# A change to a kernel

A Trainium2 kernel in raw Bass. Each change is traced through the code before it is run; then its result is given, and at the end why.

## The inputs

From the reference program:

~~~python
D_MODEL = 1024
BATCH = 1
SEQ = 1024
DEPTH = 1
GRID_W = 64
CTX_LEN = 256
RET_HEADS = 4
RET_DV = D_MODEL // (2 * RET_HEADS)
RET_DK = RET_DV // 2
HG_HEADS = 4
HG_DV = D_MODEL // (2 * HG_HEADS)
HG_DK = HG_DV
RET_QK_W = RET_HEADS * RET_DK
RET_V_W = RET_HEADS * RET_DV
HG_K_W = HG_HEADS * HG_DK
HG_V_W = HG_HEADS * HG_DV
PROJ_WIDTHS = (RET_QK_W, RET_QK_W, RET_V_W, RET_V_W, HG_K_W, HG_K_W, HG_K_W, HG_V_W, HG_V_W)
PROJ_W = sum(PROJ_WIDTHS)
CHUNK = 64
ROPE_BASE = 10000.0
EPS = 1e-6
N_EXPERTS = 32
TOP_K = 4
D_FF = D_MODEL
SWIGLU_LIMIT = 7.0
SWIGLU_ALPHA = 1.702
MOE_BLOCK = 128
kernel_name = "hybrid_retention_hgrn2_moe_dit"
_drawn_inputs = setup_inputs
def setup_inputs(seed: int = 0) -> dict:
    key = jax.random.key(seed)
    ks = jax.random.split(key, 20)
    f32 = jnp.float32
    sd = D_MODEL ** -0.5
    nrm = lambda k, s: jax.random.normal(k, s, f32)
    return {
        "x": nrm(ks[0], (BATCH, SEQ, D_MODEL)),
        "c": nrm(ks[1], (BATCH, D_MODEL)),
        "ctx": nrm(ks[2], (BATCH, CTX_LEN, D_MODEL)),
        "c_ctx": nrm(ks[3], (D_MODEL,)),
        "w_ada": nrm(ks[4], (DEPTH, D_MODEL, 6 * D_MODEL)) * sd,
        "b_ada": nrm(ks[5], (DEPTH, 6 * D_MODEL)) * 0.02,
        "norm_mix_w": 1.0 + 0.02 * nrm(ks[6], (DEPTH, D_MODEL)),
        "norm_ffn_w": 1.0 + 0.02 * nrm(ks[7], (DEPTH, D_MODEL)),
        "w_in": nrm(ks[8], (DEPTH, D_MODEL, PROJ_W)) * sd,
        "w_out": nrm(ks[9], (DEPTH, D_MODEL, D_MODEL)) * sd,
        "hg_lb": nrm(ks[10], (DEPTH + 1, 2, HG_K_W)) * 0.5,
        "hg_norm_w": 1.0 + 0.02 * nrm(ks[11], (DEPTH, HG_DV)),
        "router_w": nrm(ks[12], (DEPTH, D_MODEL, N_EXPERTS)) * sd,
        "router_b": nrm(ks[13], (DEPTH, N_EXPERTS)) * 0.01,
        "w1": nrm(ks[14], (DEPTH, N_EXPERTS, D_MODEL, 2 * D_FF)) * sd,
        "b1": nrm(ks[15], (DEPTH, N_EXPERTS, 2 * D_FF)) * 0.02,
        "w2": nrm(ks[16], (DEPTH, N_EXPERTS, D_FF, D_MODEL)) * (D_FF ** -0.5),
        "b2": nrm(ks[17], (DEPTH, N_EXPERTS, D_MODEL)) * 0.02,
        "norm_final_w": 1.0 + 0.02 * nrm(ks[18], (D_MODEL,)),
    }
def setup_inputs(seed=0):
    import zlib
    import numpy as np
    out = dict(_drawn_inputs(seed))
    spreads = {}
    factors = {'hg_lb': 2.714,
     'hg_norm_w': 2.982,
     'router_b': 2.855,
     'b1': 6.587,
     'b2': 8.0,
     'norm_final_w': 2.874}
    for name, (base, spread) in spreads.items():
        noise = np.random.default_rng([zlib.crc32(name.encode()), seed]).standard_normal(out[name].shape)
        drawn = base * np.exp(spread * noise) if base else spread * noise
        out[name] = jnp.asarray(drawn.astype(out[name].dtype))
    for name, factor in factors.items():
        out[name] = (out[name] * factor).astype(out[name].dtype)
    return out
~~~

## The kernel

This version passes the check below. Parts that the changes do not touch are left out, as marked.

~~~python
from contextlib import ExitStack
from itertools import accumulate
import numpy as np
import concourse.bass as bass
from concourse import mybir
F32 = mybir.dt.float32
F32R = mybir.dt.float32r
U32 = mybir.dt.uint32
I32 = mybir.dt.int32
ALU = mybir.AluOpType
ACT = mybir.ActivationFunctionType
AX = mybir.AxisListType
P = 128
D = 1024
KT = D // P
CTX, SEQ = 256, 1024
CT, LT = CTX // P, SEQ // P
# ... lines 18 to 23 left out
NE = 32
TOPK = 4
EPS = 1e-6
CAP = 256
LIMIT = 7.0
PARTS = SEQ // CAP
UNITS = NE + TOPK * SEQ // CAP
# ... lines 31 to 38 left out
def constants():
# ... lines 40 to 55 left out
    out["retcols"] = col.transpose(1, 0, 2).astype(f)
    row = np.stack([np.stack([gf[i] ** (p + 1), gb[i] ** (P - p)]) for i in h], 1).astype(f)
    out["retrows"] = np.broadcast_to(row.reshape(1, -1), (RDK, row.size)).copy()
    out["far_mask"] = ((s == q) | (s // 32 != q // 32)).astype(f)
    r, c = p[:, None] % 32, np.arange(32)[None, :]
    out["near_masks"] = np.stack([(r // (2 * hl) == c // (2 * hl)) & (r // hl != c // hl) for hl in FINE], 1).astype(f).reshape(P, -1)
    out["scanmask"] = np.tile((np.arange(SEQ // 2) % P != 0).astype(f)[None], (P, 1))
# ... lines 63 to 68 stand in the diff
    e, part = np.arange(NE)[:, None], CAP * np.arange(PARTS)[None]
    out["unit_ids"] = np.concatenate([0 * e + np.arange(UNITS)[None], e, 0 * e + part, e * SEQ + part], 1).astype(f)
    return out
def alone(engine, passed):
    engine.sem_inc(passed, 1)
class Steps:
    def __init__(self, engine, sem, base=0):
        self.engine, self.sem, self.base, self.n = engine, sem, base, 0
# ... lines 77 to 80 left out
    def wait(self, n=None):
# ... lines 82 to 88 left out
    def sb(self, name, shape, dt=F32):
        return self.ctx.enter_context(self.nc.sbuf_tensor(name, shape, dt))
    def sb_twice(self, name, shape):
        at = -(-self.nc.sbuf_base // 32) * 32
# ... lines 93 to 96 left out
    def sem(self, name):
        self.sems.append(self.sem_ctx.enter_context(self.nc.semaphore(name)))
        return self.sems[-1]
# ... lines 100 to 289 left out
    at = h * P + (O_ZF, O_ZB, O_HQ)[i]
# ... lines 291 to 294 left out
def hgrn2(nc, m, dram, keep):
    with ExitStack() as ctx:
# ... lines 297 to 310 left out
        at = lambda name, size, offset, dt=F32R: nc.alloc_sbuf_tensor_at(name, [P, size], dt, offset=offset)
# ... lines 312 to 333 left out
        first_at = nc.sbuf_base
# ... lines 335 to 371 left out
        tb = [t.ps("h_tb"), po]
# ... lines 373 to 377 left out
        S = {x: t.sem("h_" + x) for x in names}
        v_out = [t.sem(f"h_v_out{i}") for i in range(4)]
# ... lines 380 to 418 left out
        def tiles(x):
# ... lines 420 to 973 left out
        def _(v):
# ... lines 975 to 1049 left out
            def states(h, d):
# ... lines 1051 to 1059 left out
                first, order = (0, range(LT - 1)) if d == 0 else (LT - 1, range(LT - 1, 0, -1))
# ... lines 1061 to 1167 left out
def project_retention(nc, m, dram, keep):
    with ExitStack() as ctx:
# ... lines 1170 to 1184 left out
        S = {x: t.sem("p_" + x) for x in names}
# ... lines 1186 to 1227 left out
        def _(pe):
            def keep_warm(n):
                for _ in range(n):
                    pe.matmul(prow[:, 0:P], keep["ident"][:], keep["ident"][:], start=True, stop=True)
# ... lines 1232 to 1331 left out
def retention(nc, m, dram, keep):
    with ExitStack() as ctx:
# ... lines 1334 to 1346 left out
        tb = [t.ps(f"r_tb{i}") for i in range(2)]
# ... lines 1348 to 1352 left out
        S = {x: t.sem("r_" + x) for x in names}
        o = keep["ret_o"]
        ident = keep["ident"]
        both = lambda h: rqk[:, CT:, h * P:(h + 1) * P]
# ... lines 1357 to 1365 left out
        def _(pe):
# ... lines 1367 to 1400 left out
            def keep_warm(bank, n):
                for _ in range(n):
                    pe.matmul(bank[:, 0:P], ident[:], ident[:], start=True, stop=True)
# ... lines 1404 to 1494 left out
        def _(v):
            c = Steps(v, S["dve"])
            def states(h):
# ... lines 1498 to 1513 left out
                v.sem_inc(S["states_ready"], 1)
# ... lines 1515 to 1534 left out
def route(nc, m, dram, keep):
    with ExitStack() as ctx:
# ... lines 1537 to 1543 left out
        earlier = t.sb("o_earlier", [P, P])
        tokens = t.sb("o_tokens", [P, LT])
        experts = t.sb("o_experts", [P, NE])
# ... lines 1547 to 1554 stand in the diff
        eps = t.sb("o_eps", [P, 1])
        warm = t.sb("o_warm", [P, 1])
        vv = [t.sb(f"o_v{j}", [P, D]) for j in range(2)]
# ... lines 1558 to 1560 left out
        top = t.sb("o_top", [P, LT, 8])
# ... lines 1562 to 1569 left out
        gate_of = t.sb("o_gate_of", [P, NE])
# ... lines 1571 to 1573 left out
        sel = t.sb("o_sel", [P, LT, NE])
        seen = t.sb("o_seen", [P, LT + 1, NE])
        place = t.sb("o_place", [P, LT, NE])
# ... lines 1577 to 1580 left out
        units = t.sb("o_units", [NE, 4, UNITS])
        mine = t.sb("o_mine", [NE, PARTS, UNITS])
        iota = t.sb("o_iota", [NE, UNITS + 1 + 2 * PARTS])
        tb = [t.ps(f"o_tb{i}") for i in range(2)]
        py = [t.ps(f"o_py{j}", [P, 2, 512]) for j in range(2)]
        small, pb = t.ps("o_small"), t.ps("o_pb")
# ... lines 1587 to 1597 stand in the diff
        x_in = [t.sem(f"o_x_in{j}") for j in range(XS)]
        ident = keep["ident"]
        b2raw, g2rows = x[XS - 2], x[XS - 1]
        b1rows = part[:, 0:4 * P].rearrange("p (t q) -> p t q", t=4)
        raw, wlo, whi = keep["slots"], keep["slots_r"], keep["whi"]
# ... lines 1603 to 1609 stand in the diff
                if i >= XS:
                    sp.wait_ge(sum_out[i % XS], 16 * (i // XS))
                sp.dma_start(x[i % XS][:], dram["x"][0][i * P:(i + 1) * P, :]).then_inc(x_in[i % XS], 16)
            for n, dst in enumerate((g1, shift, scale)):
                sp.dma_start(dst[:], dram["ada_rows"][:, n * D:(n + 1) * D].to_broadcast((P, D))).then_inc(S["const_in"], 16)
            sp.dma_start(fw[:], dram["norm_ffn_w"].to_broadcast((P, D))).then_inc(S["const_in"], 16)
            for i in range(2):
                load(i)
            sp.dma_start(rw[:], dram["router_w"][0].rearrange("(k p) e -> p k e", p=P)).then_inc(S["rw_in"], 16)
            sp.dma_start(rb[:], dram["router_b"].to_broadcast((P, NE))).then_inc(S["const_in"], 16)
# ... lines 1620 to 1625 stand in the diff
            for i in range(4):
                sp.dma_start(b2raw[i * NE:(i + 1) * NE, :], dram["b2"][0]).then_inc(S["b2_in"], 16)
            sp.dma_start(g2rows[:], dram["ada_rows"][:, 3 * D:].to_broadcast((P, D))).then_inc(S["b2_in"], 16)
# ... lines 1629 to 1631 left out
            def store_sum(i):
                sp.wait_ge(S["sum_ready"], i + 1)
                sp.dma_start(dram["sum"][i * P:(i + 1) * P, :], x[i % XS][:]).then_inc(sum_out[i % XS], 16)
            for i in range(LT):
                sp.wait_ge(S["v_ready"], i + 1)
                sp.dma_start(dram["v_rows"][i * P:(i + 1) * P, :], vv[i % 2][:]).then_inc(v_out[i % 2], 16)
                if i == 0:
                    sp.wait_ge(S["b2_ready"], 1)
# ... lines 1640 to 1645 left out
            sp.wait_ge(S["y_done"], LT + 1)
# ... lines 1647 to 1652 left out
            for j in range(2):
                sp.wait_ge(v_out[j], 16 * LT // 2)
# ... lines 1655 to 1657 left out
        def _(pe):
            def turn_merged(i):
                if i == 0:
                    pe.wait_ge(keep["hg_in"], 16)
                pe.wait_ge(S["vT_ready"], 2 * max(0, i - 2))
# ... lines 1663 to 1668 left out
            def project_out(i):
                if i >= 2:
                    pe.wait_ge(S["h_ready"], i - 1)
                for k in range(KT):
# ... lines 1673 to 1678 left out
                    if i == 0 and k % 2 == 0:
                        pe.wait_ge(S["wlo_made"], k // 2 + 1)
# ... lines 1681 to 1686 left out
                mm.then_inc(S["y_done"], 1)
            def project_last(i):
                pe.wait_ge(S["h_ready"], i - 1)
                for n in range(2):
# ... lines 1691 to 1702 left out
                    mm.then_inc(S["y_done"], 1)
            def logits(i):
# ... lines 1705 to 1712 left out
                for k in range(KT):
                    if k % 4 == 0:
                        pe.wait_ge(S["vT_ready"], 2 * i + k // 4 + 1)
# ... lines 1716 to 1722 left out
            def last_rows(i):
                pe.wait_ge(S["gates_low"], 2 * i + 2)
                pe.wait_ge(S["h_ready"], LT)
                if i == LT - 1:
                    pe.wait_ge(S["sum_ready"], LT - 2)
                for n in range(2):
                    pe.matmul(rows_bank(i)[:, n, :], gT[i % 2][:], b2rows[:, n * 512:(n + 1) * 512], start=True, stop=True).then_inc(S["shared_done"], 1)
            def turn_gates(i):
                pe.wait_ge(S["gates_ready"], i + 1)
                pe.wait_ge(S["sum_ready"], min(i, LT - 3))
                pe.transpose(pg(i), gates4[i % 2][:].rearrange("p g e -> p (g e)"), ident[:]).then_inc(S["gates_turned"], 1)
            def shared_rows(i, n):
                if n == 0:
                    pe.wait_ge(S["gates_low"], 2 * i + 2)
                    if i == 0:
                        pe.wait_ge(S["b2_ready"], 1)
                pe.wait_ge(S["sum_part"], i)
                pe.wait_ge(S["sum_ready"], i)
# ... lines 1741 to 1746 stand in the diff
            keep_warm(12, 1)
            turn_merged(0)
            for i in range(LT):
                if i + 1 < LT:
                    if i == 0:
                        keep_warm(14, 1)
# ... lines 1753 to 1757 left out
                if i == 0:
                    pe.wait_ge(S["rw_in"], 16)
                    pe.wait_ge(S["late_in"], 16)
                    pe.wait_ge(S["set"], 2)
# ... lines 1762 to 1766 left out
            keep_warm(7)
            places(LT - 2)
            last_rows(LT - 3)
# ... lines 1770 to 1781 stand in the diff
            last_rows(LT - 1)
# ... lines 1783 to 1791 stand in the diff
                for n in range(2):
                    act.wait_ge(S["m_turned"], 2 * i + n + 1)
                    act.activation(mhi[i % 2][:, 4 * n:4 * n + 4, :], tb[n][:].rearrange("p (k n) -> p k n", k=4), ACT.Copy).then_inc(S["mhi_ready"], 1)
# ... lines 1795 to 1804 left out
            def turned_rows(i):
                for n in range(2):
                    act.wait_ge(S["v_turned"], 2 * i + n + 1)
                    act.wait_ge(S["logits_done"], i)
                    act.activation(vT[:, 4 * n:4 * n + 4, :], tb[n][:].rearrange("p (k n) -> p k n", k=4), ACT.Copy).then_inc(S["vT_ready"], 1)
            act.wait_ge(S["set"], 3)
            for j in range(SLOTS):
                act.wait_ge(keep["w_out_in"][j], 16)
                act.activation(whi[j][:], raw[j][:], ACT.Copy).then_inc(S["whi_made"], 1)
                if j == 0:
                    high_rows(0)
            def high_gates(i):
                act.wait_ge(S["gates_turned"], i + 1)
                act.wait_ge(S["shared_done"], 2 * max(0, i - 1))
                act.activation(gT[i % 2][:], pg(i), ACT.Copy).then_inc(S["gates_high"], 1)
            for i in range(LT):
# ... lines 1821 to 1828 left out
                if i == 2:
                    act.wait_ge(S["b2_scaled"], 1)
                    act.activation(b2rows[:], b2raw[:], ACT.Copy).then_inc(S["b2_high"], 1)
# ... lines 1832 to 1845 left out
            act.wait_ge(S["y_done"], LT + 1)
# ... lines 1847 to 1851 left out
        def _(v):
            c = Steps(v, S["dve"])
            def low_rows(i):
                for n in range(2):
                    v.wait_ge(S["mhi_ready"], 2 * i + n + 1)
                    at = (slice(None), slice(4 * n, 4 * n + 4), slice(None))
                    v.tensor_tensor(mlo[i % 2][at], tb[n][:].rearrange("p (k n) -> p k n", k=4), mhi[i % 2][at].bitcast(F32), ALU.subtract).then_inc(S["mlo_ready"], 1)
            def residual(i):
                h = x[i % XS]
                v.wait_ge(S["y_done"], i + 1)
# ... lines 1862 to 1866 left out
            def residual_last(i):
# ... lines 1868 to 1870 left out
                for n in range(2):
                    at = slice(n * 512, (n + 1) * 512)
                    v.wait_ge(S["y_done"], i + n + 1)
# ... lines 1874 to 1879 left out
            def normed(i):
# ... lines 1881 to 1883 left out
                if i >= 2:
                    v.wait_ge(v_out[i % 2], 16 * (i // 2))
# ... lines 1886 to 1888 left out
            def choose(i):
                v.wait_ge(S["logits_done"], i + 1)
                v.tensor_tensor(lg[:, i, :], pl[:, 0:NE], rb[:], ALU.add).then_inc(S["lg_ready"], 1)
# ... lines 1892 to 1894 left out
                v.tensor_tensor(ex[:, i, :], top[:, i, 0:TOPK], top[:, i, 0:1].to_broadcast((P, TOPK)), ALU.subtract).then_inc(S["top_ready"], 1)
# ... lines 1896 to 1899 left out
                v.tensor_reduce(sel[:, i, :], hot[i % 2][:].rearrange("p k e -> p e k"), AX.X, ALU.add).then_inc(S["sel_ready"], 1)
                v.wait_ge(S["sel_ready"], i + 1)
                v.wait_ge(S["seen_ready"], i + 1)
                v.tensor_tensor(seen[:, i + 1, :], seen[:, i, :], sel[:, i, :], ALU.add).then_inc(S["seen_ready"], 1)
# ... lines 1904 to 1913 left out
                v.tensor_scalar(pairs[:, i, :, 1], ex[:, i, :], den[:, i:i + 1], None, ALU.mult).then_inc(S["pairs_ready"], 1)
            def gates_by_expert(i):
# ... lines 1916 to 1921 stand in the diff
            def low_gates(i):
                v.wait_ge(S["gates_high"], i + 1)
                for at in (NE, 3 * NE):
                    v.tensor_tensor(gT[i % 2][at:at + NE], pg(i)[at:at + NE], gT[i % 2][at:at + NE].bitcast(F32), ALU.subtract).then_inc(S["gates_low"], 1)
            def add_shared(i, n):
                at = slice(n * 512, (n + 1) * 512)
                v.wait_ge(S["shared_done"], 2 * i + n + 1)
# ... lines 1929 to 1931 left out
                v.tensor_tensor(x[i % XS][:, at], pb[:], x[i % XS][:, at], ALU.add).then_inc(S["sum_ready" if n else "sum_part"], 1)
            def add_last(i):
                v.wait_ge(S["shared_done"], 2 * i + 2)
                v.wait_ge(S["squared"], i + 1)
                v.wait_ge(S["v_ready"], i + 1)
                v.tensor_tensor(x[i % XS][:], rows_bank(i)[:].rearrange("p a n -> p (a n)"), x[i % XS][:], ALU.add).then_inc(S["sum_ready"], 1)
            v.memset(ones[:], 1.0).then_inc(S["set"], 1)
            v.memset(seen[:, 0, :], 0.0).then_inc(S["seen_ready"], 1)
            v.memset(den[:], 0.0).then_inc(S["set"], 1)
            v.memset(eps[:], EPS).then_inc(S["set"], 1)
            v.memset(yo[:], 0.0).then_inc(S["zeroed"], 1)
            for j in range(SLOTS):
                v.wait_ge(S["whi_made"], j + 1)
                v.tensor_tensor(wlo[j][:], raw[j][:], whi[j][:].bitcast(F32), ALU.subtract).then_inc(S["wlo_made"], 1)
                if j == 0:
                    low_rows(0)
            v.wait_ge(S["const_in"], 16 * NCONST)
# ... lines 1949 to 1951 left out
            for i in range(LT):
# ... lines 1953 to 1969 left out
                if i == 1:
                    v.wait_ge(S["b2_in"], 16 * 5)
                    v.tensor_tensor(b2raw[:], b2raw[:], g2rows[:], ALU.mult).then_inc(S["b2_scaled"], 1)
                if i == 2:
                    v.wait_ge(S["b2_high"], 1)
                    v.wait_ge(S["b2_scaled"], 1)
                    v.tensor_tensor(b2rows[2 * NE:], b2raw[2 * NE:], b2rows[2 * NE:].bitcast(F32), ALU.subtract).then_inc(S["b2_ready"], 1)
                    v.wait_ge(S["bias_high"], 1)
                    rows = slice(NE, 2 * NE)
                    v.tensor_tensor(bias[rows], yo[rows].rearrange("p b n -> p (b n)"), bias[rows].bitcast(F32), ALU.subtract).then_inc(S["bias_ready"], 1)
# ... lines 1980 to 1992 left out
            ids = iota[:, UNITS:UNITS + 1]
            begin, begin_all = iota[:, UNITS + 1:UNITS + 1 + PARTS], iota[:, UNITS + 1 + PARTS:]
            v.wait_ge(S["counted"], 1)
            c.link(v.tensor_copy(cnt[:, 0:1], pl[0:NE, 0:1]))
            c.link(v.tensor_tensor(more[:, 1, :], cnt[:, 0:1].to_broadcast((NE, PARTS)), begin, ALU.subtract))
# ... lines 1998 to 2003 stand in the diff
            v.wait_ge(S["counted"], 2)
            c.link(v.tensor_copy(cnt[:, 1:2], pl[0:NE, 0:1]))
            c.link(v.tensor_tensor(more[:, 2, :], cnt[:, 1:2].to_broadcast((NE, PARTS)), iota[:, 0:PARTS], ALU.add))
            for j in range(PARTS):
                c.did(v.tensor_scalar(mine[:, j, :], iota[:, 0:UNITS], more[:, 2, j:j + 1], more[:, 0, j:j + 1], ALU.is_equal, ALU.mult))
# ... lines 2009 to 2011 left out
            c.did(v.tensor_scalar(units[:, 2, :], iota[:, 0:UNITS], 0.0, n_parts[:], ALU.is_equal, ALU.mult))
# ... lines 2013 to 2015 left out
                c.did(v.scalar_tensor_tensor(units[:, 1, :], mine[:, j, :], more[:, 1, j:j + 1], units[:, 1, :], ALU.mult, ALU.add))
                c.link(v.scalar_tensor_tensor(units[:, 3, :], mine[:, j, :], begin_all[:, j:j + 1], units[:, 3, :], ALU.mult, ALU.add))
            v.sem_inc(S["unit_step"], 1)
            for at in range(NE, P, NE):
                c.did(v.tensor_copy(keep["own"][at:at + NE], keep["own"][0:NE]))
            add_last(LT - 1)
            v.wait_ge(S["counted"], 3)
            v.tensor_copy(keep["units"][:], pl[0:1, 0:4 * UNITS]).then_inc(S["units_done"], 1)
            v.wait_ge(S["units_done"], 1)
            v.tensor_scalar(keep["units"][:, 2 * UNITS + 1:2 * UNITS + 2], pl[0:1, 2 * UNITS:2 * UNITS + 1], -1.0, None, ALU.add).then_inc(S["units_done"], 1)
# ... lines 2026 to 2028 left out
            c.link(v.tensor_copy(keep["b1T"][:], tb[0][:].rearrange("p (e c) -> p c e", c=2 * KT)))
            c.link(v.tensor_scalar(keep["b1T"][:, KT:, :], keep["b1T"][:, KT:, :], 1.0, None, ALU.add))
# ... lines 2031 to 2045 stand in the diff
        at -= 4 * tiles * HEADS * P
        keep[name + "_at"] = at
        keep[name] = nc.alloc_sbuf_tensor_at(name, [P, tiles, HEADS * P], F32, offset=at)
    for name, shape in (("decay", [P, HEADS, P]), ("dcol", [P, HEADS, 5])):
        at -= -(-4 * shape[1] * shape[2] // 32) * 32
        keep[name] = nc.alloc_sbuf_tensor_at(name, shape, F32, offset=at)
    keep["ret_top"] = at
def shared(nc, keep):
    at = SBUF_TOP
    def top(name, shape, dt=F32):
        nonlocal at
        at -= 4 * int(np.prod(shape[1:]))
        return nc.alloc_sbuf_tensor_at(name, shape, dt, offset=at)
    keep["whi"] = [top(f"whi{i}", [P, WSLOT], F32R) for i in range(RING)]
# ... lines 2060 to 2065 stand in the diff
    if i < 8:
        col = (i // 2 % 2) * D + (i // 4) * 512
# ... lines 2068 to 2073 left out
def experts(nc, m, dram, keep):
    with ExitStack() as ctx:
        t = Machine(nc, ctx).stage(keep)
        NB = CAP // P
# ... lines 2078 to 2082 left out
        pick1 = keep["pick"]
        w_in = keep["w_in"]
# ... lines 2085 to 2091 stand in the diff
        g2 = t.sb("e_g2", [P, D])
        spark = t.sb("e_spark", [1, 1])
        ms, power = t.sb("e_ms", [P, LT + NB]), t.sb("e_power", [P, LT])
# ... lines 2095 to 2111 stand in the diff
        ACC_OF = [0, 1, 2, 0]
        Y_ACC = [1, 2]
        block = ctx.enter_context(nc.Block())
        def units_of(e):
            return e.snap(e.value_load(U[0:1, 2 * UNITS:2 * UNITS + 1], min_val=2, max_val=UNITS - 1))
# ... lines 2117 to 2126 left out
        def by_column(tile):
            return tile[:].rearrange("p b n -> p (b n)").rearrange("p (c n) -> p c n", n=CAP)
        @block.sync
# ... lines 2130 to 2136 stand in the diff
            with sp.Fori(0, before_last) as u:
                en = expert_of(sp, u + 1)
                for i in range(PIECES):
                    sp.wait_ge(S["piece_done"], u * PIECES + (i + 1))
                    alone(sp, S["s_passed"])
                    load_piece(sp, dram, keep, raw[i], i, bass.ds(en, 1))
# ... lines 2143 to 2150 left out
            sp.wait_ge(S["scattered"], before_last * (16 * NB))
# ... lines 2152 to 2165 left out
        def _(g):
            def load_lists(u):
                at = g.value_load(U[0:1, bass.ds(u + 3 * UNITS, 1)], min_val=0, max_val=NE * SEQ - CAP)
                g.dma_start(lists[:], dram["lists"][bass.ds(at, CAP), :].rearrange("(b p) c -> p b c", p=P)).then_inc(lists_in, 16)
            def gather(b):
                g.indirect_dma_start(xg[b][:], None, dram["v_rows"], bass.IndirectOffsetOnAxis(ap=idx_next[:, b:b + 1], axis=0),
                                     bounds_check=SEQ - 1, oob_is_err=False).then_inc(gath[b], 16)
            def last_sum(b):
                g.indirect_dma_start(xg[b][:], None, dram["sum"], bass.IndirectOffsetOnAxis(ap=idx_mid[:, b:b + 1], axis=0),
                                     bounds_check=SEQ - 1, oob_is_err=False).then_inc(gath[b], 16)
            def last_store(b):
                g.indirect_dma_start(dram["out"][0], bass.IndirectOffsetOnAxis(ap=idx_mid[:, b:b + 1], axis=0), xg[b][:], None,
                                     bounds_check=SEQ - 1, oob_is_err=False).then_inc(S["last_out"], 16)
# ... lines 2179 to 2184 left out
            def rows_free(u):
                g.wait_ge(S["turned"], u * GROUPS + (FIRST + 2))
                for b in range(NB):
# ... lines 2188 to 2197 stand in the diff
                alone(g, S["g_passed"])
                load_lists(u + 1)
                g.wait_ge(S["next_ready"], u + 2)
                rows_free(u)
                alone(g, S["g_passed"])
                for b in range(NB):
                    gather(b)
                cnt = count_of(g, u)
                g.wait_ge(S["scattered"], u * (16 * NB))
                g.wait_ge(S["y_taken"], u * 2 + 2)
                g.wait_ge(S["now_ready"], u + 1)
# ... lines 2209 to 2218 left out
            g.wait_ge(S["mid_ready"], n_units)
# ... lines 2220 to 2222 left out
            g.wait_ge(S["scattered"], before_last * (16 * NB))
# ... lines 2224 to 2234 left out
            for b in range(NB):
                g.wait_ge(gath[b], n_units * 16 + 16)
            alone(g, S["g_passed"])
            g.wait_ge(S["last_out"], 16 * NB)
# ... lines 2239 to 2244 left out
        def _(pe):
            n_units = units_of(pe)
            def turn(src, at, bank):
                for k in range(4):
                    tt = pe.transpose(tb[bank][:, k * P:(k + 1) * P], src[:, (4 * at + k) * P:(4 * at + k + 1) * P], ident[:])
                return tt
# ... lines 2251 to 2261 stand in the diff
                def body(nb):
                    def bank_free(g):
                        pe.wait_ge(S["lo_made"], base + (AFTER[nb][g - 2] if g >= 2 else 0))
                    def turn_rows(b, r, g):
                        bank_free(g)
                        turn(xg[b], r, g % 2).then_inc(S["turned"], TURN_STEP[nb][g])
# ... lines 2268 to 2276 left out
                    def products(i, b):
# ... lines 2278 to 2281 left out
                        if b == 0:
                            pe.wait_ge(S["wlo_made"], u * PIECES + (i + 1))
# ... lines 2284 to 2288 left out
                    def turned_products(i, rows):
                        out = by_column(acc[ACC_OF[i // 2]])
                        for c in range(4):
                            for k in range(KH):
                                w = slice(k * 512 + c * P, k * 512 + (c + 1) * P)
                                kk = i % 2 * KH + k
                                first = rows == "high" and i % 2 == 0 and k == 0 and c % 2 == 0
# ... lines 2296 to 2301 left out
                    def up(i):
# ... lines 2303 to 2305 left out
                        pe.wait_ge(S["wlo_made"], u * PIECES + (i + 1))
                        turned_products(i, "high")
                        turned_products(i, "low").then_inc(S["piece_done"], 1)
                    def first_pair():
# ... lines 2310 to 2313 left out
                        for i in range(2):
                            pe.wait_ge(S["wlo_made"], u * PIECES + (i + 1))
# ... lines 2316 to 2363 left out
        def _(act):
            act.sem_inc(S["whi_made"], RING - 1)
# ... lines 2366 to 2421 left out
            for b in range(NB):
                act.wait_ge(S["row_added"], b + 1)
                act.wait_ge(S["squared"], LT + b)
                act.activation(square, xg[b][:], ACT.Square, accum_out=ms[:, LT + b:LT + b + 1]).then_inc(S["squared"], 1)
        @block.vector
        def _(v):
            n_units = units_of(v)
            def rest(i, u):
                v.wait_ge(S["whi_made"], u * PIECES + (i + 1))
                v.tensor_tensor(wlo[i % PIECES][:], raw[i % PIECES][:], whi[i % RING][:].bitcast(F32), ALU.subtract).then_inc(S["wlo_made"], 1)
            def next_index(loads):
                v.wait_ge(lists_in, loads)
                v.tensor_copy(idx_next[:], lists[:, :, 0]).then_inc(S["next_ready"], 1)
            def low_part(to, hi, k4, b, g, count, step):
                v.wait_ge(S["hi_made"], count)
                at = (slice(None), slice(4 * k4, 4 * k4 + 4), slice(b * P, (b + 1) * P))
                v.tensor_tensor(to[at], tb[g % 2][:].rearrange("p (k n) -> p k n", k=4), hi[at].bitcast(F32), ALU.subtract).then_inc(S["lo_made"], step)
# ... lines 2439 to 2453 stand in the diff
                base = u * GROUPS + FIRST
                v.wait_ge(S["next_ready"], u + 1)
                v.wait_ge(S["now_ready"], u)
                v.wait_ge(S["y_taken"], u * 2)
                v.tensor_copy(gate_mid[:], lists[:, :, 1]).then_inc(S["gates_ready"], 1)
                v.tensor_copy(idx_mid[:], idx_next[:]).then_inc(S["mid_ready"], 1)
                def body(nb):
                    def part(to, hi, k4, b, g):
                        low_part(to, hi, k4, b, g, base + AFTER[nb][g], STEP[nb][g])
                    def act_part(hf):
# ... lines 2464 to 2466 left out
                        else:
                            at = (slice(None), slice(4 * hf, 4 * hf + 4), slice(None))
                            v.wait_ge(S["hi_made"], base + AFTER[nb][g])
                            v.tensor_tensor(alo[at], by_column(lin), ahi[at].bitcast(F32), ALU.subtract).then_inc(S["lo_made"], STEP[nb][g])
# ... lines 2471 to 2476 left out
                    def gated(hf):
                        v.wait_ge(S["piece_done"], u * PIECES + (4 * hf + 2))
                        if nb == 2:
                            v.wait_ge(S["bcol_ready"], u + 1)
# ... lines 2481 to 2483 left out
                    def linear(hf):
# ... lines 2485 to 2487 left out
                        v.wait_ge(S["lo_made"], base + (AFTER[nb][ACT_GROUP[nb][0]] if hf else 0))
# ... lines 2489 to 2508 left out
                    rest(3, u)
                    rest(4, u)
                    gated(0)
                    rest(5, u)
                    rest(6, u)
                    linear(0)
# ... lines 2515 to 2521 stand in the diff
                    gated(1)
                    rest(9, u)
                    linear(1)
                    rest(10, u)
                    act_part(1)
                    rest(11, u)
# ... lines 2528 to 2533 left out
                    v.wait_ge(S["scattered"], u * (16 * NB))
                    v.wait_ge(S["mid_ready"], u + 1)
                    v.tensor_copy(idx_now[:], idx_mid[:]).then_inc(S["now_ready"], 1)
                    v.wait_ge(S["gates_ready"], u + 1)
                    rest(14, u)
                    v.wait_ge(S["piece_done"], u * PIECES + PIECES)
                    v.wait_ge(S["const_in"], 16)
# ... lines 2541 to 2543 left out
            for b in range(NB):
                v.wait_ge(gath[b], n_units * 16 + 16)
                v.wait_ge(S["y_taken"], n_units * 2)
                alone(v, S["v_passed"])
                v.tensor_tensor(xg[b][:], yo[:, b, :], xg[b][:], ALU.add).then_inc(S["row_added"], 1)
# ... lines 2549 to 2554 left out
            for b in range(NB):
                v.scalar_tensor_tensor(xg[b][:], xg[b][:], ms[:, LT + b:LT + b + 1], nw, ALU.mult, ALU.mult).then_inc(S["last_ready"], 1)
IN = ["x", "c", "ctx", "c_ctx", "w_ada", "b_ada", "norm_mix_w", "norm_ffn_w", "w_in", "w_out", "hg_lb",
      "hg_norm_w", "router_w", "router_b", "w1", "b1", "w2", "b2", "norm_final_w"]
def build(nc, dram, stages=99):
    with ExitStack() as ctx:
        m = Machine(nc, ctx)
        dram["ada_rows"] = nc.dram_tensor("ada_rows", [1, 4 * D], F32, kind="Internal").ap()
        dram["v_rows"] = nc.dram_tensor("v_rows", [SEQ, D], F32, kind="Internal").ap()
        dram["sum"] = nc.dram_tensor("sum", [SEQ + CAP, D], F32, kind="Internal").ap()
        dram["lists"] = nc.dram_tensor("lists", [NE * SEQ, 2], F32, kind="Internal").ap()
# ... lines 2566 to 2569 left out
        keep = dict(
# ... lines 2571 to 2574 left out
            ident=m.sb("ident", [P, P]), const_in=m.sem("const_in"),
# ... lines 2576 to 2586 left out
                project_retention(nc, m, dram, keep)
        keep["units"] = m.sb("units", [1, 4 * UNITS], I32)
# ... lines 2589 to 2594 stand in the diff
            keep["hg_o"] = t.sb("hg_o", [P, LT, HEADS * P])
            if stages >= 2:
# ... lines 2597 to 2606 left out
    arrays, dram = {}, {}
# ... lines 2608 to 2616 left out
~~~

## The check

Each version is built for the chip and then run in the instruction-level simulator with its race detector on. The run must end, and the outputs must be finite and agree with the reference within bounds. A version can fail by a data race, a semaphore race, a deadlock, NaN or inf, wrong values, a read of memory that it has not written, or a refusal by the build. The simulator fills memory that was never written with NaN and refuses most reads of bytes that still belong to an earlier tile.

## Change 1, to the kernel above

~~~diff
--- before.py
+++ after.py
@@ -63,6 +63,9 @@
     out["earlier"] = (s < q).astype(f)
     out["tokens"] = (np.arange(LT)[None] * P + p[:, None]).astype(f)
     out["experts"] = np.tile(np.arange(NE, dtype=f)[None], (P, 1))
+    q = np.arange(CAP)
+    offsets = np.stack([SEQ + q.reshape(-1, P).T, np.zeros((P, CAP // P))], 2).reshape(P, -1)
+    out["first_list"] = np.concatenate([np.tile(q[None], (P, 1)), out["tokens"] - SEQ, offsets], 1).astype(f)
     place = np.arange(NE * SEQ)
     out["empty_lists"] = np.stack([SEQ + place % CAP, 0 * place], 1).astype(f)
     out["spare_rows"] = np.zeros((CAP, D), f)
@@ -1547,8 +1550,13 @@
         base = t.sb("o_base", [P, NE])
         ones = t.sb("o_ones", [P, P])
         x = [t.sb(f"o_x{j}", [P, D]) for j in range(XS)]
-        mhi = [t.sb(f"o_mhi{j}", [P, KT, P], F32R) for j in range(2)]
+        NB = CAP // P
+        mhi = [nc.alloc_sbuf_tensor_at(f"o_mhi{j}", [P, KT, P], F32R, offset=keep["xg_at"][j]) for j in range(2)]
+        first_at = -(-nc.sbuf_base // 32) * 32
         mlo = [t.sb(f"o_mlo{j}", [P, KT, P], F32R) for j in range(2)]
+        first_hot = nc.alloc_sbuf_tensor_at("o_first_hot", [P, LT, CAP], F32, offset=first_at)
+        first = t.sb("o_first", [P, CAP + LT + 2 * NB])
+        first_pair = t.sb("o_first_pair", [P, LT, 2])
         part = t.sb("o_part", [P, D])
         sq = t.sb("o_sq", [P, D])
         ms = [t.sb(f"o_ms{j}", [P, 1]) for j in range(2)]
@@ -1587,11 +1595,14 @@
         pl, pp = small[:, 0:2 * P], small[:, 2 * P:]
         pg = lambda i: (pb if i < LT - 1 else tb[1])[:, 0:P]
         rows_bank = lambda i: py[(i + LT) % 2]
+        listed = tb[0][:, 0:2 * NB].rearrange("p (b c) -> p b c", c=2)
+        xg, lists, idx_next, gath = keep["xg"], keep["lists"], keep["idx_next"], keep["gath"]
         names = """rw_in late_in const_in dve set whi_made wlo_made m_turned mhi_ready mlo_ready y_done h_ready squared root_ready v_ready
         v_turned vT_ready logits_done lg_ready top_ready exped sel_ready placed_done pairs_ready
         dest_ready scattered seen_ready counted unit_step units_done
         zeroed bias_in bias_high bias_ready first_high b1_in b1_turned
-        b2_in b2_scaled b2_high b2_ready gates_ready gates_turned gates_high gates_low shared_done sum_part sum_ready""".split()
+        b2_in b2_scaled b2_high b2_ready gates_ready gates_turned gates_high gates_low shared_done sum_part sum_ready
+        gate_kept first_hot xg_set listed list_made""".split()
         S = {n: t.sem("o_" + n) for n in names}
         v_out = [t.sem(f"o_v_out{j}") for j in range(2)]
         sum_out = [t.sem(f"o_sum_out{j}") for j in range(XS)]
@@ -1603,7 +1614,7 @@
         yo, bias = keep["yo"], keep["bias"]
         assert nc.sbuf_base <= keep["top"]
         block = ctx.enter_context(nc.Block())
-        NCONST = 8
+        NCONST = 9
         @block.sync
         def _(sp):
             def load(i):
@@ -1620,6 +1631,7 @@
             sp.dma_start(tokens[:], dram["tokens"]).then_inc(S["const_in"], 16)
             sp.dma_start(experts[:], dram["experts"]).then_inc(S["const_in"], 16)
             sp.dma_start(iota[:], dram["unit_ids"]).then_inc(S["const_in"], 16)
+            sp.dma_start(first[:], dram["first_list"]).then_inc(S["const_in"], 16)
             sp.dma_start(earlier[:], dram["earlier"]).then_inc(S["late_in"], 16)
             for i in range(2, XS - 2):
                 load(i)
@@ -1741,6 +1753,16 @@
                 if n == 1:
                     pe.wait_ge(S["sum_part"], i + 1)
                 pe.matmul(pb[:], gT[i % 2][:], b2rows[:, n * 512:(n + 1) * 512], start=True, stop=True).then_inc(S["shared_done"], 1)
+            def first_list(tiles):
+                pe.wait_ge(S["first_hot"], 2 * tiles[-1] + 2)
+                pe.wait_ge(S["gate_kept"], tiles[-1] + 1)
+                if tiles[0] == 0:
+                    pe.wait_ge(S["vT_ready"], 2 * LT)
+                for i in tiles:
+                    for b in range(NB):
+                        mm = pe.matmul(listed[:, b, :], first_hot[:, i, b * P:(b + 1) * P], first_pair[:, i, :], start=(i == 0 and b == 0), stop=(i == LT - 1), skip_group_check=True)
+                if tiles[-1] == LT - 1:
+                    mm.then_inc(S["listed"], 1)
             def keep_warm(n, bank=LT % 2):
                 for _ in range(n):
                     pe.matmul(py[bank][:, 0, 0:P], ident[:], ident[:], start=True, stop=True)
@@ -1770,12 +1792,14 @@
             keep_warm(8)
             logits(LT - 1)
             turn_gates(LT - 2)
+            first_list(range(LT - 1))
             places(LT - 1)
             pe.wait_ge(S["seen_ready"], 1 + LT)
             pe.wait_ge(S["lg_ready"], LT)
             pe.wait_ge(S["dest_ready"], LT)
             pe.matmul(pl[0:NE, 0:1], seen[:, LT, :], ones[:, 0:1], start=True, stop=True).then_inc(S["counted"], 1)
             turn_gates(LT - 1)
+            first_list(range(LT - 1, LT))
             last_rows(LT - 2)
             pe.wait_ge(S["unit_step"], 1)
             pe.matmul(pl[0:NE, 0:1], earlier[0:NE, 0:NE], n_parts[:], start=True, stop=True).then_inc(S["counted"], 1)
@@ -1783,9 +1807,12 @@
             pe.wait_ge(S["unit_step"], 2)
             pe.matmul(pl[0:1, 0:4 * UNITS], ones[0:NE, 0:1], units[:].rearrange("e a u -> e (a u)"), start=True, stop=True).then_inc(S["counted"], 1)
             pe.wait_ge(S["b1_in"], 16)
+            pe.wait_ge(S["list_made"], 2)
             for i in range(4):
                 tt = pe.transpose(tb[0][:, i * P:(i + 1) * P], b1rows[:, i, :], ident[:])
             tt.then_inc(S["b1_turned"], 1)
+            pe.wait_ge(S["sum_ready"], LT - 1)
+            keep_warm(12)
         @block.scalar
         def _(act):
             def high_rows(i):
@@ -1916,6 +1943,7 @@
                 v.wait_ge(S["pairs_ready"], i + 1)
                 c.link(v.tensor_tensor(gated[:], hot[i % 2][:], pairs[:, i, :, 1].unsqueeze(2).to_broadcast((P, TOPK, NE)), ALU.mult))
                 c.link(v.tensor_reduce(gate_of[:], gated[:].rearrange("p k e -> p e k"), AX.X, ALU.add))
+                v.tensor_copy(first_pair[:, i, 1:2], gate_of[:, 0:1]).then_inc(S["gate_kept"], 1)
                 if i >= 2:
                     v.wait_ge(S["gates_turned"], i - 1)
                 v.tensor_copy(gates4[i % 2][:], gate_of[:].unsqueeze(1).to_broadcast((P, 4, NE))).then_inc(S["gates_ready"], 1)
@@ -1998,6 +2026,10 @@
             c.link(v.tensor_scalar(more[:, 0, :], more[:, 1, :], 0.0, None, ALU.is_gt))
             c.link(v.memset(more[0:1, 0, 0:1], 1.0))
             v.tensor_reduce(n_parts[:], more[:, 0, :], AX.X, ALU.add).then_inc(S["unit_step"], 1)
+            v.wait_ge(S["listed"], 1)
+            offsets = first[:, CAP + LT:].rearrange("p (b c) -> p b c", c=2)
+            v.tensor_tensor(idx_next[:], listed[:, :, 0], offsets[:, :, 0], ALU.add).then_inc(S["list_made"], 1)
+            v.tensor_tensor(lists[:], listed, offsets, ALU.add).then_inc(S["list_made"], 1)
             low_gates(LT - 1)
             add_last(LT - 2)
             v.wait_ge(S["unit_step"], 1)
@@ -2031,15 +2063,33 @@
         @block.gpsimd
         def _(g):
             t.clear_stale(g)
+            def first_places(i):
+                g.tensor_scalar(first_hot[:, i, :], first[:, 0:CAP], place[:, i, 0:1], sel[:, i, 0:1], ALU.is_equal, ALU.mult).then_inc(S["first_hot"], 1)
+                g.tensor_tensor(first_pair[:, i, 0:1], first[:, CAP + i:CAP + i + 1], place[:, i, 0:1], ALU.subtract).then_inc(S["first_hot"], 1)
             g.wait_ge(keep["emptied"], 32)
+            g.wait_ge(S["const_in"], 16 * NCONST)
             for n in range(LT * TOPK):
+                if n == TOPK * (LT - 2):
+                    g.wait_ge(S["y_done"], LT + 1)
+                    for x_ in xg:
+                        g.memset(x_[:], 0.0).then_inc(S["xg_set"], 1)
+                    for i in range(LT - 2):
+                        first_places(i)
                 if n % TOPK == 0:
                     g.wait_ge(S["dest_ready"], n // TOPK + 1)
+                    if n // TOPK >= LT - 2:
+                        first_places(n // TOPK)
                     g.wait_ge(S["pairs_ready"], n // TOPK + 1)
                 g.indirect_dma_start(dram["lists"], bass.IndirectOffsetOnAxis(ap=desti[:, n:n + 1], axis=0),
                                      pairs[:, n // TOPK, n % TOPK, :], None).then_inc(S["scattered"], 16)
+            g.wait_ge(S["list_made"], 2)
+            g.wait_ge(S["xg_set"], NB)
+            for j in range(2):
+                g.wait_ge(v_out[j], 16 * LT // 2)
+            for b in range(NB):
+                g.indirect_dma_start(xg[b][:], None, dram["v_rows"], bass.IndirectOffsetOnAxis(ap=idx_next[:, b:b + 1], axis=0),
+                                     bounds_check=SEQ - 1, oob_is_err=False).then_inc(gath[b], 16)
             g.wait_ge(S["scattered"], 16 * TOPK * LT)
-            g.dma_start(keep["lists"][:], dram["lists"][0:CAP, :].rearrange("(b p) c -> p b c", p=P)).then_inc(keep["lists_in"], 16)
 def resident(nc, keep):
     at = SBUF_TOP
     for name, tiles in (("rqk", NT), ("rv", NT), ("rg", LT)):
@@ -2060,6 +2110,8 @@
     keep["yo"] = top("yo", [P, CAP // P, D])
     keep["bias"] = top("bias", [P, 2 * D], F32R)
     keep["pick"] = top("pick", [P, P], F32R)
+    keep["xg"] = [top(f"xg{i}", [P, D]) for i in range(CAP // P)]
+    keep["xg_at"] = [at + 4 * D * (CAP // P - 1 - i) for i in range(CAP // P)]
     keep["top"] = at
 def load_piece(sp, dram, keep, raw, i, e):
     w = (dram["w1"] if i < 8 else dram["w2"])[0][e, :, :].rearrange("a (k p) n -> p (a k) n", p=P)
@@ -2085,7 +2137,7 @@
         lists, lists_in = keep["lists"], keep["lists_in"]
         xhi, xlo = t.sb("e_xhi", [P, KT, CAP], F32R), t.sb("e_xlo", [P, KT, CAP], F32R)
         ahi, alo = t.sb("e_ahi", [P, KT, CAP], F32R), t.sb("e_alo", [P, KT, CAP], F32R)
-        xg = [t.sb(f"e_xg{i}", [P, D]) for i in range(NB)]
+        xg = keep["xg"]
         glu, sig = t.sb("e_glu", [P, NB, 512]), t.sb("e_sig", [P, NB, 512])
         lin = t.sb("e_lin", [P, NB, 512])
         bcol = t.sb("e_bcol", [P, 2 * KT])
@@ -2095,17 +2147,17 @@
         square = glu[:].rearrange("p b n -> p (b n)")
         nw = raw[3][:, 0:D]
         total = [raw[SLOTS + i // 2][:, i % 2 * D:(i % 2 + 1) * D] for i in range(LT)]
-        idx_next = t.sb("e_idx_next", [P, NB], U32)
+        idx_next = keep["idx_next"]
         idx_mid, gate_mid = t.sb("e_idx_mid", [P, NB], U32), t.sb("e_gate_mid", [P, NB])
         idx_now = t.sb("e_idx_now", [P, NB], U32)
         acc = [t.ps(f"e_acc{i}", [P, NB, 512]) for i in range(3)]
         tb = [t.ps(f"e_tb{i}") for i in range(2)]
-        names = """const_in set bcol_ready mid_ready next_ready now_ready pick_ready gates_ready whi_made wlo_made
+        names = """const_in bcol_ready mid_ready next_ready now_ready pick_ready gates_ready whi_made wlo_made
         piece_done glu_ready lin_ready mix_ready sig_made act_ready turned hi_made lo_made y_taken scattered
         g_passed a_passed s_passed v_passed power_set row_added squared mean_ready rooted row_ready row_out last_ready last_out""".split()
         S = {n: t.sem("e_" + n) for n in names}
         total_in = [t.sem(f"e_total_in{i}") for i in range(LT)]
-        gath = [t.sem(f"e_gath{i}") for i in range(NB)]
+        gath = keep["gath"]
         ident, U, own = keep["ident"], keep["units"], keep["own"]
         assert nc.sbuf_base <= keep["top"]
         FIRST, GROUPS = 2, 8
@@ -2130,7 +2182,6 @@
         def _(sp):
             n_units = units_of(sp)
             before_last = sp.snap(sp.value_load(U[0:1, 2 * UNITS + 1:2 * UNITS + 2], min_val=1, max_val=UNITS - 2))
-            sp.wait_ge(S["lo_made"], FIRST)
             sp.dma_start(g2[:], dram["ada_rows"][:, 3 * D:].to_broadcast((P, D))).then_inc(S["const_in"], 16)
             for i in range(SLOTS, PIECES):
                 load_piece(sp, dram, keep, raw[i], i, slice(0, 1))
@@ -2188,10 +2239,6 @@
                     g.wait_ge(gath[b], u * 16 + 16)
             n_units = units_of(g)
             before_last = g.snap(g.value_load(U[0:1, 2 * UNITS + 1:2 * UNITS + 2], min_val=1, max_val=UNITS - 2))
-            g.wait_ge(S["next_ready"], 1)
-            g.wait_ge(S["set"], NB)
-            for b in range(NB):
-                gather(b)
             t.clear_stale(g)
             with g.Fori(0, before_last) as u:
                 g.wait_ge(S["mid_ready"], u + 1)
@@ -2251,11 +2298,10 @@
             def keep_warm(n):
                 for _ in range(n):
                     pe.matmul(acc[0][:, 0, 0:P], ident[:], ident[:], start=True, stop=True)
-            keep_warm(24)
             pe.wait_ge(gath[0], 16)
             for r in range(FIRST):
                 turn(xg[0], r, r % 2).then_inc(S["turned"], 1)
-            keep_warm(8)
+            keep_warm(4)
             with pe.Fori(0, n_units) as u:
                 cnt = count_of(pe, u)
                 base = u * GROUPS + FIRST
@@ -2439,15 +2485,13 @@
             def pick(u):
                 v.tensor_copy(pick1[0:2 * NE], own[0:2 * NE, bass.ds(u, 1)].to_broadcast((2 * NE, P))).then_inc(S["pick_ready"], 1)
                 v.tensor_copy(bcol[:], keep["b1T"][:, :, bass.ds(expert_of(v, u), 1)].rearrange("p c e -> p (c e)")).then_inc(S["bcol_ready"], 1)
-            for x in xg:
-                v.memset(x[:], 0.0).then_inc(S["set"], 1)
             v.memset(power[:], -0.5).then_inc(S["power_set"], 1)
-            next_index(16)
+            v.sem_inc(S["next_ready"], 1)
             pick(0)
             rest(0, 0)
-            rest(1, 0)
             for r in range(FIRST):
                 low_part(xlo, xhi, r, 0, r, r + 1, 1)
+            rest(1, 0)
             rest(2, 0)
             with v.Fori(0, n_units) as u:
                 cnt = count_of(v, u)
@@ -2515,7 +2559,7 @@
                     for b in range(NB):
                         v.wait_ge(gath[b], u * 16 + 16)
                     v.wait_ge(S["mid_ready"], u + 1)
-                    next_index(u * 16 + 32)
+                    next_index(u * 16 + 16)
                     rest(7, u)
                     rest(8, u)
                     act_part(0)
@@ -2589,6 +2633,7 @@
         keep["own"] = m.sb("own", [P, UNITS])
         keep["b1T"] = m.sb("b1T", [P, 2 * KT, NE])
         keep["lists"], keep["lists_in"] = m.sb("list_now", [P, CAP // P, 2]), m.sem("lists_in")
+        keep["idx_next"], keep["gath"] = m.sb("idx_next", [P, CAP // P], U32), [m.sem(f"gath{i}") for i in range(CAP // P)]
         with ExitStack() as mix:
             t = Machine(nc, mix)
             keep["ret_o"] = t.sb("ret_o", [P, HEADS, LT, P])
~~~

### Trace

1. Hunks in order.
 - constants: `first_list`, [128, 256+8+4] fp32.
 - route memory: `mhi` moves to `xg_at`, `first_hot` overlays `mlo`, and `first` and `first_pair` are new.
 - route names: the view `listed` on `tb[0]`, five semaphores, `NCONST` 9 and one more load.
 - route PE: `first_list`, a `list_made` wait before the b1 transposes, and a tail `keep_warm(12)`.
 - route DVE: `gate_kept`, then writes of `idx_next` and `lists`.
 - route GpSimd: `first_places`, memsets of `xg`, the two gathers, and no initial list load.
 - shared: `xg` and `xg_at`.
 - experts: `xg`, `idx_next` and `gath` come from keep, `set` goes, the sync `lo_made` wait goes, the first gathers go, warming shrinks, `rest(1, 0)` moves, and the `next_index` count drops by 16.
 - build: `idx_next` and `gath`.

2. Does the table give the right list? Columns 0:256 hold q, 256:264 hold token-1024, and 264:268 hold (1024+q, 0) for b=0,1 with q=b*128+p. A token with rank r<256 in expert 0 puts 1 in column r and contributes token-1024-r. Adding 1024+r gives the token. An empty place gives 1024+q with gate 0, the same as `empty_lists`. This needs `place[:, i, 0]` to be the rank. Its computation is left out, but `begin_all` and the lists use e*SEQ offsets, and that is 0 for e=0. Rebinding `q` in `constants` harms no printed later line.

3. Address overlays. `xg0` is allocated at T-4096 and `xg1` at T-8192, so `at`=T-8192. `xg_at[0]` = at+4096 and `xg_at[1]` = at, both matching. One `mhi` is 8*128*4 = 4096 bytes. Two `mlo` are 8192 bytes and `first_hot` is 8*256*4 = 8192, so it covers exactly them.

4. Can GpSimd overwrite `mhi` or `mlo` while they are in use? It waits `y_done` >= LT+1 = 9. Seven `project_out` calls give 7 and `project_last` gives 2, so 9 is the last projection. The skill's TensorE page says matmuls complete in program order, so every PE read is over. The ACT and DVE producers of those tiles come before the matmuls that consume them. All `first_places` calls follow this wait.

5. GpSimd trips. At n=20 it waits `dest_ready` 6. At n=24 it waits `y_done` 9, does two memsets, runs `first_places(0..5)` (12 increments), waits `dest_ready` 7, and `first_places(6)` makes 14. At n=28, `dest_ready` 8 leads to 16. `place` and `sel` are indexed by tile, so nothing is recycled. `first` is covered by `const_in` 144. The loads are g1, shift, scale, fw, rb, tokens, experts, iota and first, which is nine. The operands are SBUF fp32, with [P,1] scalars; none is in PSUM.

6. PE trips. `first_list(range(7))` needs `first_hot` 14, `gate_kept` 7 and `vT_ready` 16. `logits(7)` already waited 16, and `turn_gates(6)` waited `gates_ready` 7, which follows `gate_kept` 7 on DVE. `dest_ready` 7 needs `places(6)`, issued earlier. The second call needs 16 and 8. `places(7)` precedes it, the `counted` matmul waited `dest_ready` 8, and `turn_gates(7)` waited `gates_ready` 8. No cycle appears there.

7. Accumulation in `tb[0]`. `start` holds only at i=0, b=0, which clears the bank's bits. The b=1 columns 2:4 find clear bits and overwrite, then both add, as the Trainium skill's PSUM page describes for disjoint columns. Does anything touch `tb[0]` between the two calls? `places` and `counted` use `small`, `turn_gates(7)` uses `tb[1]`. The b1 transposes wait `list_made` 2, after both DVE reads.

8. DVE. `gate_of` is behind a `c.link` before the new copy. Writes of `first_pair[:, i, 1]` and `[:, i, 0]` are separate words, both awaited by PE. The wait on `listed` stands before `low_gates(7)`. What PE needs before that increment includes `gates_ready` 8, `sum_ready` 5 and `first_hot` 16. The passing order had `gates_ready` 8 issued before `low_gates(7)`. Could it lie between the `counted` wait and `low_gates(7)`? Those lines are printed and hold none, so it comes earlier. `last_rows(6)` stands after `first_list` on PE, and DVE needs it only in `add_last(6)`. The queue advances. One PSUM input and one SBUF input per instruction are legal.

9. Tail warming: `py[0]` is written after `sum_ready` 7. `rows_bank(6)` is `py[0]`, and its reader `add_last(6)` makes the seventh increment. `add_last(7)` reads `py[1]`, other banks. This closes.

10. Gathers. `list_made` 2 covers `idx_next`, and `xg_set` 2 covers the memsets, which matters because rows out of bounds are skipped. Each `v_out` receives four stores, so 64 is the full count. The gathers' readers wait `gath[b]` 16, and `next_index` at u=0 waits both `gath` before it rewrites `idx_next`. The gathers use memory allocated in `m` or the top region, which no new stage tile covers given the assertion. The DRAM list scatters are still awaited in full.

11. Counts in experts. The first DMA on `lists_in` is now unit 1's, so u=0 waits 16, a middle u=5 waits 96, and the last trip's wait falls by the same one load. The handling of the final load is left out and shifts uniformly on the printed side. `next_ready` gets 1 by `sem_inc`, so u=0's wait passes and `next_index` at u makes u+2, as GpSimd expects. `lists` and `idx_next` for unit 0 come from the preceding block, whose end orders them.

12. Removed waits. GpSimd's `next_ready` and `set` waits protected the gathers, now ordered by `list_made` and `xg_set`. Sync's `lo_made` wait preceded loads of `g2` and `raw[SLOTS:]`, whose first consumers are in this block. No printed first-phase read or write of those bytes depended on it, so it looks like bandwidth pacing. `clear_stale` concerns the former stage's semaphores, while `gath` belongs to `m`, as `lists_in` does.

13. `rest(1, 0)` now follows the two `low_part` calls. Could ACT need `wlo_made` 2 before `hi_made` 2? ACT's prologue is left out. `whi_made` starts at RING-1, so the first pieces need nothing from ACT. PE's first turns need only `gath[0]`. No printed line forms a cycle, though this remains the thinnest point.

14. Space. Route loses 8192 from its stage and the top falls 8192, and it adds 1072+64 bytes plus a small `idx_next`. Experts balances. The total cannot be formed.

15. Weighing. The riskiest new accesses are `first_hot` over `mlo` and the memset over `mhi`, closed by `g.wait_ge(S["y_done"], LT + 1)`. The gather is closed by the `gath` waits. What remains open is unseen: ACT's prologue order, and about 1.2 KB of space. The forecast is a pass.

Verdict before the run: it passes the check (chance of passing: 80 in 100).

### Result

The version passed the check. It also gave the right result on a Trainium2 chip.

## Why change 1 passed

A near version failed with a data race:

~~~text
PsumBankConflict: PSUM bank conflict (core 0): DVE READ(o_small) and the earlier PE WRITE(o_small) both use PSUM bank 6, partitions 0-31, and nothing orders them: the earlier instruction is PE instruction #4330 and engine DVE is only synchronized with PE instructions through #4320.
Prior Instruction I-8590 :  PE Matmult out=[dt.float32@o_small_set+192:[[512, 128], [1, 2]]] in=[dt.float32@o_first_pair_set+14:[[16, 128], [1, 2]], dt.float32@o_first_hot_7670_set+1792:[[2048, 128], [1, 128]]] start_tensor_calc=False stop_tensor_calc=True tile_size=(128, 128) tile_position=(0, 0) 
[cut]
~~~

From that version to this one:

~~~diff
--- before.py
+++ after.py
@@ -1596,5 +1596,5 @@
         pg = lambda i: (pb if i < LT - 1 else tb[1])[:, 0:P]
         rows_bank = lambda i: py[(i + LT) % 2]
-        listed = pl[:, 4 * UNITS:4 * UNITS + 2 * NB].rearrange("p (b c) -> p b c", c=2)
+        listed = tb[0][:, 0:2 * NB].rearrange("p (b c) -> p b c", c=2)
         xg, lists, idx_next, gath = keep["xg"], keep["lists"], keep["idx_next"], keep["gath"]
         names = """rw_in late_in const_in dve set whi_made wlo_made m_turned mhi_ready mlo_ready y_done h_ready squared root_ready v_ready
@@ -1754,4 +1754,14 @@
                     pe.wait_ge(S["sum_part"], i + 1)
                 pe.matmul(pb[:], gT[i % 2][:], b2rows[:, n * 512:(n + 1) * 512], start=True, stop=True).then_inc(S["shared_done"], 1)
+            def first_list(tiles):
+                pe.wait_ge(S["first_hot"], 2 * tiles[-1] + 2)
+                pe.wait_ge(S["gate_kept"], tiles[-1] + 1)
+                if tiles[0] == 0:
+                    pe.wait_ge(S["vT_ready"], 2 * LT)
+                for i in tiles:
+                    for b in range(NB):
+                        mm = pe.matmul(listed[:, b, :], first_hot[:, i, b * P:(b + 1) * P], first_pair[:, i, :], start=(i == 0 and b == 0), stop=(i == LT - 1), skip_group_check=True)
+                if tiles[-1] == LT - 1:
+                    mm.then_inc(S["listed"], 1)
             def keep_warm(n, bank=LT % 2):
                 for _ in range(n):
@@ -1783,4 +1793,5 @@
             logits(LT - 1)
             turn_gates(LT - 2)
+            first_list(range(LT - 1))
             places(LT - 1)
             pe.wait_ge(S["seen_ready"], 1 + LT)
@@ -1789,17 +1800,13 @@
             pe.matmul(pl[0:NE, 0:1], seen[:, LT, :], ones[:, 0:1], start=True, stop=True).then_inc(S["counted"], 1)
             turn_gates(LT - 1)
+            first_list(range(LT - 1, LT))
             last_rows(LT - 2)
             pe.wait_ge(S["unit_step"], 1)
             pe.matmul(pl[0:NE, 0:1], earlier[0:NE, 0:NE], n_parts[:], start=True, stop=True).then_inc(S["counted"], 1)
             last_rows(LT - 1)
-            pe.wait_ge(S["first_hot"], 2 * LT)
-            pe.wait_ge(S["gate_kept"], LT)
-            for b in range(NB):
-                for i in range(LT):
-                    mm = pe.matmul(listed[:, b, :], first_hot[:, i, b * P:(b + 1) * P], first_pair[:, i, :], start=(i == 0), stop=(i == LT - 1))
-            mm.then_inc(S["listed"], 1)
             pe.wait_ge(S["unit_step"], 2)
             pe.matmul(pl[0:1, 0:4 * UNITS], ones[0:NE, 0:1], units[:].rearrange("e a u -> e (a u)"), start=True, stop=True).then_inc(S["counted"], 1)
             pe.wait_ge(S["b1_in"], 16)
+            pe.wait_ge(S["list_made"], 2)
             for i in range(4):
                 tt = pe.transpose(tb[0][:, i * P:(i + 1) * P], b1rows[:, i, :], ident[:])
@@ -2020,4 +2027,8 @@
             c.link(v.memset(more[0:1, 0, 0:1], 1.0))
             v.tensor_reduce(n_parts[:], more[:, 0, :], AX.X, ALU.add).then_inc(S["unit_step"], 1)
+            v.wait_ge(S["listed"], 1)
+            offsets = first[:, CAP + LT:].rearrange("p (b c) -> p b c", c=2)
+            v.tensor_tensor(idx_next[:], listed[:, :, 0], offsets[:, :, 0], ALU.add).then_inc(S["list_made"], 1)
+            v.tensor_tensor(lists[:], listed, offsets, ALU.add).then_inc(S["list_made"], 1)
             low_gates(LT - 1)
             add_last(LT - 2)
@@ -2040,8 +2051,4 @@
             for at in range(NE, P, NE):
                 c.did(v.tensor_copy(keep["own"][at:at + NE], keep["own"][0:NE]))
-            v.wait_ge(S["listed"], 1)
-            offsets = first[:, CAP + LT:].rearrange("p (b c) -> p b c", c=2)
-            v.tensor_tensor(idx_next[:], listed[:, :, 0], offsets[:, :, 0], ALU.add).then_inc(S["list_made"], 1)
-            v.tensor_tensor(lists[:], listed, offsets, ALU.add).then_inc(S["list_made"], 1)
             add_last(LT - 1)
             v.wait_ge(S["counted"], 3)
~~~

The easiest place to break was the PSUM bank that holds `listed`. The near version put it in `pl`, at column 4 * UNITS = 192 of `o_small`. Its sixteen list matmuls followed `last_rows(LT - 1)` and waited only for `first_hot` and `gate_kept`. DVE meanwhile waits `v.wait_ge(S["counted"], 2)` and copies `pl[0:NE, 0:1]`.

The message fits. Offsets +192, +14 and +1792 are the b=0, i=7 matmul. Counting back from #4330, eight b=0 matmuls and two from `last_rows(LT - 1)` make #4320 the second `counted` matmul. The reader is likely that copy into `cnt[:, 1:2]`, on partitions 0-31. Disjoint columns do not help: the message and the Trainium skill's PSUM page both apply the rule per bank and 32-partition quadrant.

Here `listed = tb[0][:, 0:2 * NB]...` uses another bank. `pe.wait_ge(S["vT_ready"], 2 * LT)` keeps the new writes behind ACT's reads of `tb[0]`. DVE reads after `v.wait_ge(S["listed"], 1)`, and `pe.wait_ge(S["list_made"], 2)` holds back the b1 transposes. The earlier DVE wait does not deadlock, because PE issues both `first_list` calls before `last_rows(LT - 1)`, its first instruction that needs something DVE signals after that wait (`gates_low` 16, from `low_gates(LT - 1)`). A single `start` suits two column groups open together in one bank.

The trace in hindsight. Steps 6 to 8 decided it: the PE order, the single `start` in `tb[0]`, and the `listed` and `list_made` handshake. Recounts agree: `first_hot` 12, 14, 16; `y_done` 7 + 2 = 9; `v_out` 64; 268 * 4 = 1072 bytes plus 64. Step 13 rested on ACT's omitted prologue and the unprinted `RING`, step 12 on omitted first-phase consumers, step 2 on the omitted computation of `place`, and step 14 on a total that cannot be formed. The pass settles the doubts over space and prologue order for this version. The trace closed the `tb[0]` risk but ranked the SBUF overlays as riskiest; no run shows those overlays without their wait.

To carry over. When a change adds matmul output to a PSUM bank already in use, list every other engine's access to that bank on the same 32-partition quadrants, whatever the columns, and find the wait that orders each against the new writes, before and after.
